# A change to a kernel

A Trainium2 kernel in Tile. Each change is traced through the code before it is run; then its result is given, and at the end why.

## The inputs

From the reference program:

~~~python
D_MODEL = 4096
BATCH = 1
SEQ = 512
DEPTH = 1
N_MIXERS = 2
HEAD_DIM = 64
N_Q_HEADS = D_MODEL // HEAD_DIM
N_KV_HEADS = N_Q_HEADS // 8
GROUP = N_Q_HEADS // N_KV_HEADS
ATTN_INNER = N_Q_HEADS * HEAD_DIM
KV_DIM = N_KV_HEADS * HEAD_DIM
ATTN_IN_COLS = 2 * ATTN_INNER + 2 * KV_DIM
WINDOW = 128
BLOCK = 128
CONV_INNER = D_MODEL
CONV_WIDTH = 31
CONV_IN_COLS = 3 * CONV_INNER
N_ATTN_LAYERS = (DEPTH + N_MIXERS - 1) // N_MIXERS
N_CONV_LAYERS = DEPTH // N_MIXERS
EPS = 1e-5
kernel_name = "hybrid_swa_sink_conformer_conv"
_drawn_inputs = setup_inputs
def setup_inputs(seed: int = 0) -> dict:
    key = jax.random.key(seed)
    ks = jax.random.split(key, 18)
    nrm = jax.random.normal
    NA, NC = N_ATTN_LAYERS, N_CONV_LAYERS
    return {
        "x": nrm(ks[0], (BATCH, SEQ, D_MODEL), jnp.float32),
        "norm_g": 1.0 + 0.01 * nrm(ks[1], (DEPTH, D_MODEL), jnp.float32),
        "attn_w_in": nrm(ks[2], (NA, D_MODEL, ATTN_IN_COLS), jnp.float32) * D_MODEL ** -0.5,
        "attn_b_in": 0.01 * nrm(ks[3], (NA, ATTN_IN_COLS), jnp.float32),
        "attn_sinks": 0.5 * nrm(ks[4], (NA, N_Q_HEADS), jnp.float32),
        "attn_w_out": nrm(ks[5], (NA, ATTN_INNER, D_MODEL), jnp.float32) * ATTN_INNER ** -0.5,
        "attn_b_out": 0.01 * nrm(ks[6], (NA, D_MODEL), jnp.float32),
        "conv_w_in": nrm(ks[7], (NC, D_MODEL, CONV_IN_COLS), jnp.float32) * D_MODEL ** -0.5,
        "conv_b_in": 0.01 * nrm(ks[8], (NC, CONV_IN_COLS), jnp.float32),
        "conv_dw_w": nrm(ks[9], (NC, CONV_WIDTH, CONV_INNER), jnp.float32) * CONV_WIDTH ** -0.5,
        "conv_dw_b": 0.01 * nrm(ks[10], (NC, CONV_INNER), jnp.float32),
        "conv_ln_g": 1.0 + 0.01 * nrm(ks[11], (NC, CONV_INNER), jnp.float32),
        "conv_ln_b": 0.01 * nrm(ks[12], (NC, CONV_INNER), jnp.float32),
        "conv_w_out": nrm(ks[13], (NC, CONV_INNER, D_MODEL), jnp.float32) * CONV_INNER ** -0.5,
        "conv_b_out": 0.01 * nrm(ks[14], (NC, D_MODEL), jnp.float32),
        "final_g": 1.0 + 0.01 * nrm(ks[15], (D_MODEL,), jnp.float32),
    }
def setup_inputs(seed=0):
    import zlib
    import numpy as np
    out = dict(_drawn_inputs(seed))
    spreads = {}
    factors = {'norm_g': 8.0,
     'attn_b_in': 8.0,
     'attn_sinks': 64.0,
     'attn_b_out': 200.0,
     'final_g': 180.856}
    for name, (base, spread) in spreads.items():
        noise = np.random.default_rng([zlib.crc32(name.encode()), seed]).standard_normal(out[name].shape)
        drawn = base * np.exp(spread * noise) if base else spread * noise
        out[name] = __import__('jax').numpy.asarray(drawn.astype(out[name].dtype))
    for name, factor in factors.items():
        out[name] = (out[name] * factor).astype(out[name].dtype)
    return out
~~~

## The kernel

This version passes the check below.

~~~python
from contextlib import ExitStack
import concourse.bass as bass
import concourse.tile as tile
from concourse import mybir
from concourse.masks import make_identity
from concourse._compat import with_exitstack
F32 = mybir.dt.float32
F32R = mybir.dt.float32r
I32 = mybir.dt.int32
AF = mybir.ActivationFunctionType
ALU = mybir.AluOpType
AX = mybir.AxisListType
P = 128
D = 4096
S = 512
HD = 64
NH = 64
NG = 8
KT = D // P
NB = S // P
KC = 4
NC = KT // KC
TPG = 9
NT = NG * TPG
CW = 512
NCC = D // CW
EPS = 1e-5
SCALE = HD ** -0.5
BIG = -3.0e38
RAW = 5
WB = 4
@with_exitstack
def hybrid_block_kernel(
    ctx: ExitStack,
    tc: tile.TileContext,
    x: bass.AP,
    xT: bass.AP,
    norm_g: bass.AP,
    w_in: bass.AP,
    b_in: bass.AP,
    sinks: bass.AP,
    w_out: bass.AP,
    b_out: bass.AP,
    final_g: bass.AP,
    out: bass.AP,
):
    nc = tc.nc
    PS = bass.MemoryType.PSUM
    const = ctx.enter_context(tc.tile_pool(name="const", bufs=1))
    ps_m = ctx.enter_context(tc.tile_pool(name="ps_m", bufs=4, space=PS))
    wpool = ctx.enter_context(tc.tile_pool(name="wpool", bufs=1))
    xg = ctx.enter_context(tc.tile_pool(name="xg", bufs=1))
    small = ctx.enter_context(tc.tile_pool(name="small", bufs=1))
    dram = ctx.enter_context(tc.tile_pool(name="dram", bufs=1, space=bass.MemoryType.DRAM))
    ident = const.tile([P, P], F32, name="ident")
    make_identity(nc, ident)
    mask = const.tile([P, 2, P], F32, name="mask")
    nc.gpsimd.memset(mask, 1.0)
    nc.gpsimd.affine_select(
        out=mask, in_=mask, pattern=[[0, 2], [-1, P]], compare_op=ALU.is_ge,
        fill=0.0, base=0, channel_multiplier=1,
    )
    ones = const.tile([P, P], F32, name="ones")
    nc.vector.memset(ones, 1.0)
    gcol = const.tile([P, KT], F32, name="gcol")
    nc.gpsimd.dma_start(gcol, norm_g)
    bcol = const.tile([P, NT], F32, name="bcol")
    nc.gpsimd.dma_start(bcol, b_in)
    sink = const.tile([P, NH], F32, name="sink")
    nc.gpsimd.dma_start(sink, sinks.broadcast_to([P, NH]))
    nsink = const.tile([P, NH], F32, name="nsink")
    nc.vector.tensor_scalar_mul(nsink, sink, -1.0)
    rbc = const.tile([P, S], F32, name="rbc")
    def mm(*a, **k):
        tc.keep_in_program_order(nc.tensor.matmul(*a, **k))
    def tr(*a, **k):
        tc.keep_in_program_order(nc.tensor.transpose(*a, **k))
    clock = [0, 0]
    due = []
    def at(slot, fn):
        due.append((slot, len(due), fn))
    def tick():
        clock[0] += 1
        for item in sorted(d for d in due if d[0] <= clock[0]):
            due.remove(item)
            item[2]()
    gT = dram.tile([KT, P, S], F32, name="gT")
    def split(src, hi, lo):
        nc.scalar.copy(hi, src)
        nc.vector.tensor_tensor(lo, src, hi.bitcast(F32), op=ALU.subtract)
    def rsqrt(v, y, n):
        a = small.tile([P, n], F32, name="rs_a", tag="rs_a", bufs=2)
        nc.scalar.activation(a, v, AF.Sqrt)
        nc.vector.reciprocal(y, a)
        nc.vector.tensor_tensor(a, y, y, op=ALU.mult)
        nc.vector.tensor_tensor(a, a, v, op=ALU.mult)
        nc.vector.tensor_scalar(a, a, -0.5, 1.5, op0=ALU.mult, op1=ALU.add)
        nc.vector.tensor_tensor(y, y, a, op=ALU.mult)
    def load_w(src):
        raw = wpool.tile([P, CW], F32, name="raw", tag="raw", bufs=RAW)
        nc.sync.dma_start(raw, src)
        hi = wpool.tile([P, CW], F32R, name="whi", tag="whi", bufs=WB)
        lo = wpool.tile([P, CW], F32R, name="wlo", tag="wlo", bufs=WB)
        split(raw, hi, lo)
        return hi, lo
    HS = S // 2
    KG = 8
    gs = {}
    yacc = [None, None]
    def load_g(half, kc):
        gh = xg.tile([P, KG, HS], F32R, name=f"gh{half}_{kc}", tag="hi", bufs=8)
        gl = xg.tile([P, KG, HS], F32R, name=f"gl{half}_{kc}", tag="lo", bufs=8)
        gs[half, kc] = gh, gl
        for j in range(0, KG, 2):
            raw = wpool.tile([P, 2, HS], F32, name="graw", tag="raw", bufs=RAW)
            kt = kc * KG + j
            nc.sync.dma_start(
                raw, gT[kt:kt + 2, :, half * HS:(half + 1) * HS].rearrange("k p s -> p k s")
            )
            split(raw, gh[:, j:j + 2, :], gl[:, j:j + 2, :])
    def mm_out(half, cc):
        for tb in range(2):
            yacc[tb] = ps_m.tile([P, CW], F32, name="acc")
        for kt in range(KT):
            if kt == 18 and (half, cc) == (0, 0):
                load_g(0, 3)
            if kt == 8 and half == 0 and 2 <= cc < 6:
                load_g(1, cc - 2)
            wh, wl = load_w(w_out[cc, kt])
            for tb in range(2):
                ts = slice(tb * P, (tb + 1) * P)
                h, l = (t[:, kt % KG, ts] for t in gs[half, kt // KG])
                mm(yacc[tb], h, wh, start=(kt == 0), stop=False)
                mm(yacc[tb], h, wl, start=False, stop=False)
                mm(yacc[tb], l, wh, start=False, stop=(kt == KT - 1))
            if kt % 2:
                tick()
    with ExitStack() as ph:
        att = ph.enter_context(tc.tile_pool(name="att", bufs=1))
        ps_s = ph.enter_context(tc.tile_pool(name="ps_s", bufs=2, space=PS))
        ps_t = ph.enter_context(tc.tile_pool(name="ps_t", bufs=1, space=PS))
        ps_o = ph.enter_context(tc.tile_pool(name="ps_o", bufs=1, space=PS))
        xh = [None] * NC
        xl = [None] * NC
        def load_x(kc):
            xh[kc] = xg.tile([P, KC, S], F32R, name=f"xh{kc}", tag="hi", bufs=8)
            xl[kc] = xg.tile([P, KC, S], F32R, name=f"xl{kc}", tag="lo", bufs=8)
            for j in range(KC):
                kt = kc * KC + j
                raw = wpool.tile([P, S], F32, name="xraw", tag="raw", bufs=RAW)
                nc.sync.dma_start(raw, xT[kt])
                nc.scalar.activation(xh[kc][:, j, :], raw, AF.Copy, scale=gcol[:, kt:kt + 1])
                nc.vector.scalar_tensor_tensor(
                    xl[kc][:, j, :], raw, gcol[:, kt:kt + 1], xh[kc][:, j, :].bitcast(F32),
                    op0=ALU.mult, op1=ALU.subtract,
                )
        def mm_chunk(acc, t, kc):
            wh, wl = load_w(w_in[t, kc])
            for j in range(KC):
                h, l = wh[:, j * P:(j + 1) * P], wl[:, j * P:(j + 1) * P]
                xhj, xlj = xh[kc][:, j, :], xl[kc][:, j, :]
                mm(acc, h, xhj, start=(kc == 0 and j == 0), stop=False)
                mm(acc, h, xlj, start=False, stop=False)
                mm(acc, l, xhj, start=False, stop=(kc == NC - 1 and j == KC - 1))
        def scaled(acc, tag="tmp"):
            t = att.tile([P, S], F32, name=tag, tag=tag, bufs=2)
            nc.vector.tensor_tensor(t, acc, rbc, op=ALU.mult)
            return t
        def norm_row():
            W = 512
            ssq = small.tile([P, NB, D // W], F32, name="ssq")
            for b in range(NB):
                for c in range(D // W):
                    xr = att.tile([P, W], F32, name="xr", tag="tmp", bufs=2)
                    nc.gpsimd.dma_start(xr, x[b * P:(b + 1) * P, c * W:(c + 1) * W])
                    nc.scalar.activation(xr, xr, AF.Square, accum_out=ssq[:, b, c:c + 1])
            v = small.tile([P, NB], F32, name="v4")
            nc.vector.tensor_reduce(v, ssq, axis=AX.X, op=ALU.add)
            nc.vector.tensor_scalar(v, v, 1.0 / D, EPS, op0=ALU.mult, op1=ALU.add)
            r = small.tile([P, NB], F32, name="r4")
            rsqrt(v, r, NB)
            pr = ps_t.tile([P, S], F32, name="pr", tag="pt")
            for b in range(NB):
                rb = small.tile([P, P], F32, name="rb", tag="rb", bufs=2)
                nc.vector.tensor_scalar_mul(rb, ones, r[:, b:b + 1])
                mm(pr[:, b * P:(b + 1) * P], rb, ident, start=True, stop=True)
            nc.vector.tensor_copy(rbc, pr)
        def kv_tile(g, acc):
            t = g * TPG
            b = bcol[:, t:t + 1]
            tmp = scaled(acc)
            kh = att.tile([P, S], F32R, name="kh", tag="kh", bufs=1)
            kl = att.tile([P, S], F32R, name="kl", tag="kl", bufs=1)
            nc.scalar.activation(kh[0:HD], tmp[0:HD], AF.Identity, bias=b[0:HD])
            nc.vector.scalar_tensor_tensor(
                kl[0:HD], tmp[0:HD], b[0:HD], kh[0:HD].bitcast(F32), op0=ALU.add, op1=ALU.subtract
            )
            nc.scalar.copy(kh[HD:P], kh[0:HD].bitcast(F32))
            nc.vector.tensor_copy(kl[HD:P], kl[0:HD].bitcast(F32))
            vT = att.tile([P, S], F32, name="vT", tag="tmp", bufs=2)
            nc.scalar.activation(vT[HD:P], tmp[HD:P], AF.Identity, bias=b[HD:P])
            vv = att.tile([P, NB, 2, HD], F32R, name="vv", tag="vv", bufs=2)
            def values():
                pv = ps_t.tile([P, NB, HD], F32, name="pv", tag="pt")
                for n in range(NB):
                    tr(pv[:, n, :], vT[HD:P, n * P:(n + 1) * P], ident[HD:P, HD:P])
                nc.scalar.copy(vv[:, :, 0, :], pv)
                nc.vector.tensor_tensor(
                    vv[:, :, 1, :], pv, vv[:, :, 0, :].bitcast(F32), op=ALU.subtract
                )
            at(clock[0] + 2, values)
            return kh, kl, vv
        def q_tile(g, p, acc):
            t = g * TPG + 1 + 2 * p
            b = bcol[:, t:t + 1]
            tmp = scaled(acc)
            q2 = att.tile([P, 2, S], F32R, name="q2", tag="q2", bufs=2)
            lo, hi = slice(0, HD), slice(HD, P)
            for h, own, other in ((0, lo, hi), (1, hi, lo)):
                nc.scalar.activation(q2[own, h, :], tmp[own], AF.Identity, bias=b[own])
                nc.vector.scalar_tensor_tensor(
                    q2[other, h, :], tmp[own], b[own], q2[own, h, :].bitcast(F32),
                    op0=ALU.add, op1=ALU.subtract,
                )
            return q2
        def scores(g, p, n, q2, kh, kl):
            hh = g * NG + 2 * p
            ps = ps_s.tile([P, 2, 2, P], F32, name="ps")
            for h in range(2):
                qb = q2[:, h, n * P:(n + 1) * P]
                o = ps[:, h, :, :] if n else ps[:, h, 1, :]
                ks = slice((n - 1) * P, (n + 1) * P) if n else slice(0, P)
                mm(o, qb, kh[:, ks], start=True, stop=False)
                mm(o, qb, kl[:, ks], start=False, stop=True)
            sm = ps[:, :, 0, :]
            if n == 0:
                nc.vector.memset(sm, BIG)
            nc.vector.copy_predicated(sm, mask.bitcast(I32), ps[:, :, 1, :])
            nm = small.tile([P, 2], F32, name="nm", tag="nm", bufs=3)
            nc.vector.tensor_reduce(nm, sm, axis=AX.X, op=ALU.max, negate=True)
            nc.vector.scalar_tensor_tensor(
                nm, nm, SCALE, nsink[:, hh:hh + 2], op0=ALU.mult, op1=ALU.min
            )
            es = small.tile([P, 2], F32, name="es", tag="es", bufs=3)
            nc.vector.tensor_tensor(es, nm, sink[:, hh:hh + 2], op=ALU.add)
            pr = att.tile([P, 2, P], F32, name="prob", tag="prob", bufs=3)
            den = small.tile([P, 2], F32, name="den", tag="den", bufs=3)
            for h in range(2):
                nc.scalar.activation(
                    pr[:, h, :], ps[:, h, 0, :], AF.Exp, bias=nm[:, h:h + 1], scale=SCALE,
                    accum_out=den[:, h:h + 1],
                )
            nc.scalar.activation(es, es, AF.Exp)
            nc.vector.tensor_tensor(den, den, es, op=ALU.add)
            nc.vector.reciprocal(den, den)
            for h in range(2):
                nc.vector.tensor_scalar_mul(pr[:, h, :], pr[:, h, :], den[:, h:h + 1])
            return pr
        def turn(n, pr):
            pt = ps_t.tile([P, 2, P], F32, name="pt", tag="pt")
            for h in range(2):
                tr(pt[:, h, :], pr[:, h, :], ident)
            ph_ = att.tile([P, 2, P], F32R, name="ph", tag="ph", bufs=2)
            pl_ = att.tile([P, 2, P], F32, name="pl", tag="pl", bufs=2)
            nc.scalar.copy(ph_, pt)
            nc.vector.tensor_tensor(pl_, pt, ph_.bitcast(F32), op=ALU.subtract)
            parts = []
            for cur in ((True, False) if n else (True,)):
                for src in (ph_.bitcast(F32), pl_):
                    w = att.tile([P, 2, P], F32R, name="pw", tag="pw", bufs=8)
                    nc.gpsimd.affine_select(
                        out=w, in_=src, fill=0.0,
                        pattern=[[0, 2], [1 if cur else -1, P]],
                        compare_op=ALU.is_ge if cur else ALU.is_gt,
                        base=0, channel_multiplier=-1 if cur else 1,
                    )
                    parts.append((n if cur else n - 1, w))
            return parts
        def attend(po, parts, vv):
            for i, (blk, w) in enumerate(parts):
                mm(po, vv[:, blk, :, :], w, start=(i == 0), stop=(i == len(parts) - 1))
        LAG, STEP = 2, 3
        def pair(g, p, q2, kh, kl, vv, then):
            o = att.tile([P, S], F32, name="o", tag="o", bufs=2)
            lo, hi = slice(0, HD), slice(HD, P)
            po = [None]
            def first(n):
                pr = scores(g, p, n, q2, kh, kl)
                at(clock[0] + LAG, lambda: second(n, pr))
            def second(n, pr):
                parts = turn(n, pr)
                at(clock[0] + LAG, lambda: third(n, parts))
            def third(n, parts):
                if n % 2 == 0:
                    po[0] = ps_o.tile([P, 2, 2, P], F32, name="po")
                attend(po[0][:, n % 2], parts, vv)
                if n % 2 == 0:
                    return
                ov = o.rearrange("p (m n q) -> p m n q", m=NB // 2, q=P)[:, n // 2]
                for h, own, other in ((0, lo, hi), (1, hi, lo)):
                    ot = att.tile([P, 2, P], F32, name="ot", tag="ot", bufs=2)
                    nc.scalar.copy(ot[own], po[0][other, :, h, :])
                    nc.vector.tensor_tensor(ov[own], po[0][own, :, h, :], ot[own], op=ALU.add)
                if n == NB - 1:
                    then(o)
            for n in range(NB):
                clock[1] = max(clock[1] + STEP, clock[0] + LAG)
                at(clock[1], lambda n=n: first(n))
        def gate(g, p, acc):
            t = g * TPG + 2 + 2 * p
            z = scaled(acc, "z")
            nc.scalar.activation(z, z, AF.Silu, bias=bcol[:, t:t + 1])
            return z
        def finish(g, p, o, z):
            nc.vector.tensor_tensor(o, o, z, op=ALU.mult)
            nc.gpsimd.dma_start(gT[g * 4 + p], o)
        class Group:
            pass
        def evacuate(t, acc):
            g, i = divmod(t, TPG)
            if i == 0:
                st.kv = kv_tile(g, acc)
                return
            p = (i - 1) // 2
            have = st.have.setdefault(t - (i - 1) % 2, {})
            def both(**k):
                have.update(k)
                if len(have) == 2:
                    finish(g, p, have["o"], have["z"])
            if i % 2:
                pair(g, p, q_tile(g, p, acc), *st.kv, lambda o: both(o=o))
            else:
                both(z=gate(g, p, acc))
        st = Group()
        st.have = {}
        NPRE = 4
        accs = [ps_m.tile([P, S], F32, name="acc") for _ in range(NPRE)]
        for kc in range(NC):
            load_x(kc)
            for t in range(NPRE):
                mm_chunk(accs[t], t, kc)
        norm_row()
        for t in range(NPRE):
            evacuate(t, accs[t])
        for t in range(NPRE, NT):
            acc = ps_m.tile([P, S], F32, name="acc")
            for kc in range(NC):
                mm_chunk(acc, t, kc)
                if t == NT - 1 and 0 < kc < 4:
                    load_g(0, kc - 1)
                tick()
            evacuate(t, acc)
        mm_out(0, 0)
        while due:
            tick()
    outp = ctx.enter_context(tc.tile_pool(name="outp", bufs=1))
    for half in range(2):
        ys = [outp.tile([P, D], F32, name=f"y{tb}", tag="y", bufs=2) for tb in range(2)]
        ssq = [small.tile([P, NCC], F32, name=f"sq{tb}", tag="sq", bufs=4) for tb in range(2)]
        for cc in range(NCC):
            cs = slice(cc * CW, (cc + 1) * CW)
            bo = outp.tile([P, CW], F32, name="bo", tag="bo", bufs=2)
            nc.gpsimd.dma_start(bo, b_out[:, cs].broadcast_to([P, CW]))
            fg = outp.tile([P, CW], F32, name="fg", tag="fg", bufs=2)
            nc.gpsimd.dma_start(fg, final_g[:, cs].broadcast_to([P, CW]))
            xbs = []
            for tb in range(2):
                r0 = half * HS + tb * P
                xb = outp.tile([P, CW], F32, name="xb", tag="xb", bufs=3)
                nc.gpsimd.dma_start(xb, x[r0:r0 + P, cs])
                nc.gpsimd.tensor_tensor(xb, xb, bo, op=ALU.add)
                xbs.append(xb)
            if (half, cc) != (0, 0):
                mm_out(half, cc)
            for tb in range(2):
                y = ys[tb][:, cs]
                nc.vector.tensor_tensor(xbs[tb], yacc[tb], xbs[tb], op=ALU.add)
                nc.vector.tensor_tensor(y, xbs[tb], fg, op=ALU.mult)
                nc.scalar.activation(
                    xbs[tb], xbs[tb], AF.Square, accum_out=ssq[tb][:, cc:cc + 1]
                )
        for tb in range(2):
            r0 = half * HS + tb * P
            v = small.tile([P, 1], F32, name="v1", tag="v1", bufs=2)
            nc.vector.tensor_reduce(v, ssq[tb], axis=AX.X, op=ALU.add)
            nc.vector.tensor_scalar(v, v, 1.0 / D, EPS, op0=ALU.mult, op1=ALU.add)
            r = small.tile([P, 1], F32, name="r1", tag="r1", bufs=2)
            rsqrt(v, r, 1)
            for c in range(4):
                cs = slice(c * (D // 4), (c + 1) * (D // 4))
                if c % 2:
                    nc.scalar.mul(ys[tb][:, cs], ys[tb][:, cs], r)
                else:
                    nc.vector.tensor_scalar_mul(ys[tb][:, cs], ys[tb][:, cs], r)
                nc.sync.dma_start(out[r0:r0 + P, cs], ys[tb][:, cs])
def _columns():
    cols = []
    for g in range(NG):
        cols += range(D + g * HD, D + (g + 1) * HD)
        cols += range(D + NG * HD + g * HD, D + NG * HD + (g + 1) * HD)
        for p in range(4):
            c = g * 512 + p * P
            cols += range(c, c + P)
            cols += range(D + 2 * NG * HD + c, D + 2 * NG * HD + c + P)
    return cols
def kernel(x, norm_g, attn_w_in, attn_b_in, attn_sinks, attn_w_out, attn_b_out, final_g, **_):
    import numpy as np
    import concourse.bacc as bacc
    from concourse.bass_utils import run_bass_kernel_spmd
    cols = _columns()
    x2 = np.ascontiguousarray(x[0])
    w = np.asarray(attn_w_in)[0][:, cols]
    arrays = {
        "x": x2,
        "xT": np.ascontiguousarray(x2.T).reshape(KT, P, S),
        "norm_g": np.ascontiguousarray(np.asarray(norm_g)[0].reshape(KT, P).T),
        "w_in": np.ascontiguousarray(
            w.reshape(NC, KC, P, NT, P).transpose(3, 0, 2, 1, 4)
        ).reshape(NT, NC, P, KC * P),
        "b_in": np.ascontiguousarray(np.asarray(attn_b_in)[0][cols].reshape(NT, P).T),
        "sinks": np.ascontiguousarray(np.asarray(attn_sinks)[0])[None],
        "w_out": np.ascontiguousarray(
            np.asarray(attn_w_out)[0].reshape(KT, P, NCC, CW).transpose(2, 0, 1, 3)
        ),
        "b_out": np.ascontiguousarray(np.asarray(attn_b_out)[0])[None],
        "final_g": np.ascontiguousarray(final_g)[None],
    }
    nc = bacc.Bacc("TRN2", target_bir_lowering=False, num_devices=1)
    args = [
        nc.dram_tensor(f"in_{k}", a.shape, mybir.dt.from_np(a.dtype), kind="ExternalInput").ap()
        for k, a in arrays.items()
    ]
    y = nc.dram_tensor("out_y", (S, D), F32, kind="ExternalOutput").ap()
    with tile.TileContext(nc, schedule_with_timeline_sim=True) as tc:
        hybrid_block_kernel(tc, *args, y)
    r = run_bass_kernel_spmd(nc, [{f"in_{k}": a for k, a in arrays.items()}], core_ids=[0])
    return r.results[0]["out_y"].reshape(1, S, D)
~~~

## The check

Each version is built for the chip and then run in the instruction-level simulator with its race detector on. The run must end, and the outputs must be finite and agree with the reference within bounds. A version can fail by a data race, a semaphore race, a deadlock, NaN or inf, wrong values, a read of memory that it has not written, or a refusal by the build. The simulator fills memory that was never written with NaN and refuses most reads of bytes that still belong to an earlier tile. Tile gives a tile its slot at its first write; tiles of one tag take their slots in the order in which the code first writes them, while other ready work may be reordered; a deadlock over slots is found when the kernel is built.

## Change 1, to the kernel above

~~~diff
--- before.py
+++ after.py
@@ -22,13 +22,16 @@
 NC = KT // KC
 TPG = 9
 NT = NG * TPG
+QH = P // 2
+TILES = ("kv", "q0", "q1", "z0", "q2", "z1", "q3", "z2", "z3")
 CW = 512
 NCC = D // CW
 EPS = 1e-5
 SCALE = HD ** -0.5
 BIG = -3.0e38
-RAW = 5
+RAW = 6
 WB = 4
+HOLD = 16
 @with_exitstack
 def hybrid_block_kernel(
     ctx: ExitStack,
@@ -54,22 +57,30 @@
     dram = ctx.enter_context(tc.tile_pool(name="dram", bufs=1, space=bass.MemoryType.DRAM))
     ident = const.tile([P, P], F32, name="ident")
     make_identity(nc, ident)
-    mask = const.tile([P, 2, P], F32, name="mask")
+    mask = const.tile([P, 2, QH], F32, name="mask")
     nc.gpsimd.memset(mask, 1.0)
-    nc.gpsimd.affine_select(
-        out=mask, in_=mask, pattern=[[0, 2], [-1, P]], compare_op=ALU.is_ge,
-        fill=0.0, base=0, channel_multiplier=1,
-    )
-    ones = const.tile([P, P], F32, name="ones")
-    nc.vector.memset(ones, 1.0)
+    for h in range(2):
+        rows = mask[h * QH:(h + 1) * QH]
+        nc.gpsimd.affine_select(
+            out=rows, in_=rows, pattern=[[0, 2], [-1, QH]], compare_op=ALU.is_ge,
+            fill=0.0, base=0, channel_multiplier=1,
+        )
+    one = const.tile([P, 1], F32, name="one")
+    nc.vector.memset(one, 0.0)
+    nc.scalar.activation(one, one, AF.Exp)
     gcol = const.tile([P, KT], F32, name="gcol")
-    nc.gpsimd.dma_start(gcol, norm_g)
+    nc.sync.dma_start(gcol, norm_g)
     bcol = const.tile([P, NT], F32, name="bcol")
     nc.gpsimd.dma_start(bcol, b_in)
-    sink = const.tile([P, NH], F32, name="sink")
-    nc.gpsimd.dma_start(sink, sinks.broadcast_to([P, NH]))
-    nsink = const.tile([P, NH], F32, name="nsink")
+    sink = const.tile([P, NH // 2], F32, name="sink")
+    for h in range(2):
+        nc.gpsimd.dma_start(
+            sink[h * QH:(h + 1) * QH], sinks[h:h + 1].broadcast_to([QH, NH // 2])
+        )
+    nsink = const.tile([P, NH // 2], F32, name="nsink")
     nc.vector.tensor_scalar_mul(nsink, sink, -1.0)
+    nbcol = const.tile([P, NT], F32, name="nbcol")
+    nc.vector.tensor_scalar_mul(nbcol, bcol, -1.0)
     rbc = const.tile([P, S], F32, name="rbc")
     def mm(*a, **k):
         tc.keep_in_program_order(nc.tensor.matmul(*a, **k))
@@ -106,35 +117,35 @@
     HS = S // 2
     KG = 8
     gs = {}
-    yacc = [None, None]
-    def load_g(half, kc):
-        gh = xg.tile([P, KG, HS], F32R, name=f"gh{half}_{kc}", tag="hi", bufs=8)
-        gl = xg.tile([P, KG, HS], F32R, name=f"gl{half}_{kc}", tag="lo", bufs=8)
-        gs[half, kc] = gh, gl
-        for j in range(0, KG, 2):
-            raw = wpool.tile([P, 2, HS], F32, name="graw", tag="raw", bufs=RAW)
-            kt = kc * KG + j
-            nc.sync.dma_start(
-                raw, gT[kt:kt + 2, :, half * HS:(half + 1) * HS].rearrange("k p s -> p k s")
+    def load_g(half, i):
+        kc, j = divmod(2 * i, KG)
+        if j == 0:
+            gs[half, kc] = (
+                xg.tile([P, KG, HS], F32R, name=f"gh{half}_{kc}", tag="hi", bufs=8),
+                xg.tile([P, KG, HS], F32R, name=f"gl{half}_{kc}", tag="lo", bufs=8),
             )
-            split(raw, gh[:, j:j + 2, :], gl[:, j:j + 2, :])
-    def mm_out(half, cc):
-        for tb in range(2):
-            yacc[tb] = ps_m.tile([P, CW], F32, name="acc")
+        gh, gl = gs[half, kc]
+        raw = wpool.tile([P, 2, HS], F32, name="graw", tag="raw", bufs=RAW)
+        kt = 2 * i
+        nc.sync.dma_start(
+            raw, gT[kt:kt + 2, :, half * HS:(half + 1) * HS].rearrange("k p s -> p k s")
+        )
+        split(raw, gh[:, j:j + 2, :], gl[:, j:j + 2, :])
+    def mm_out(half, cc, beside=None):
+        acc = [ps_m.tile([P, CW], F32, name="acc") for _ in range(2)]
         for kt in range(KT):
-            if kt == 18 and (half, cc) == (0, 0):
-                load_g(0, 3)
-            if kt == 8 and half == 0 and 2 <= cc < 6:
-                load_g(1, cc - 2)
+            for fn in (beside or {}).get(kt, ()):
+                fn()
             wh, wl = load_w(w_out[cc, kt])
             for tb in range(2):
-                ts = slice(tb * P, (tb + 1) * P)
-                h, l = (t[:, kt % KG, ts] for t in gs[half, kt // KG])
-                mm(yacc[tb], h, wh, start=(kt == 0), stop=False)
-                mm(yacc[tb], h, wl, start=False, stop=False)
-                mm(yacc[tb], l, wh, start=False, stop=(kt == KT - 1))
-            if kt % 2:
-                tick()
+                mm_block(acc[tb], half, kt, tb, wh, wl)
+        return acc
+    def mm_block(acc, half, kt, tb, wh, wl):
+        ts = slice(tb * P, (tb + 1) * P)
+        h, l = (t[:, kt % KG, ts] for t in gs[half, kt // KG])
+        mm(acc, h, wh, start=(kt == 0), stop=False)
+        mm(acc, h, wl, start=False, stop=False)
+        mm(acc, l, wh, start=False, stop=(kt == KT - 1))
     with ExitStack() as ph:
         att = ph.enter_context(tc.tile_pool(name="att", bufs=1))
         ps_s = ph.enter_context(tc.tile_pool(name="ps_s", bufs=2, space=PS))
@@ -166,14 +177,13 @@
             t = att.tile([P, S], F32, name=tag, tag=tag, bufs=2)
             nc.vector.tensor_tensor(t, acc, rbc, op=ALU.mult)
             return t
+        ssq = small.tile([P, NB, NC], F32, name="ssq")
+        def squares(b, c):
+            W = D // NC
+            xr = att.tile([P, W], F32, name="xr", tag="tmp", bufs=2)
+            nc.gpsimd.dma_start(xr, x[b * P:(b + 1) * P, c * W:(c + 1) * W])
+            nc.scalar.activation(xr, xr, AF.Square, accum_out=ssq[:, b, c:c + 1])
         def norm_row():
-            W = 512
-            ssq = small.tile([P, NB, D // W], F32, name="ssq")
-            for b in range(NB):
-                for c in range(D // W):
-                    xr = att.tile([P, W], F32, name="xr", tag="tmp", bufs=2)
-                    nc.gpsimd.dma_start(xr, x[b * P:(b + 1) * P, c * W:(c + 1) * W])
-                    nc.scalar.activation(xr, xr, AF.Square, accum_out=ssq[:, b, c:c + 1])
             v = small.tile([P, NB], F32, name="v4")
             nc.vector.tensor_reduce(v, ssq, axis=AX.X, op=ALU.add)
             nc.vector.tensor_scalar(v, v, 1.0 / D, EPS, op0=ALU.mult, op1=ALU.add)
@@ -181,10 +191,11 @@
             rsqrt(v, r, NB)
             pr = ps_t.tile([P, S], F32, name="pr", tag="pt")
             for b in range(NB):
-                rb = small.tile([P, P], F32, name="rb", tag="rb", bufs=2)
-                nc.vector.tensor_scalar_mul(rb, ones, r[:, b:b + 1])
+                rb = att.tile([P, 2, P], F32, name="rb", tag="prob", bufs=3)[:, 0]
+                nc.vector.tensor_copy(rb, r[:, b:b + 1].to_broadcast([P, P]))
                 mm(pr[:, b * P:(b + 1) * P], rb, ident, start=True, stop=True)
             nc.vector.tensor_copy(rbc, pr)
+        NW = S // QH + 1
         def kv_tile(g, acc):
             t = g * TPG
             b = bcol[:, t:t + 1]
@@ -197,90 +208,106 @@
             )
             nc.scalar.copy(kh[HD:P], kh[0:HD].bitcast(F32))
             nc.vector.tensor_copy(kl[HD:P], kl[0:HD].bitcast(F32))
-            vT = att.tile([P, S], F32, name="vT", tag="tmp", bufs=2)
-            nc.scalar.activation(vT[HD:P], tmp[HD:P], AF.Identity, bias=b[HD:P])
-            vv = att.tile([P, NB, 2, HD], F32R, name="vv", tag="vv", bufs=2)
-            def values():
-                pv = ps_t.tile([P, NB, HD], F32, name="pv", tag="pt")
-                for n in range(NB):
-                    tr(pv[:, n, :], vT[HD:P, n * P:(n + 1) * P], ident[HD:P, HD:P])
-                nc.scalar.copy(vv[:, :, 0, :], pv)
-                nc.vector.tensor_tensor(
-                    vv[:, :, 1, :], pv, vv[:, :, 0, :].bitcast(F32), op=ALU.subtract
-                )
-            at(clock[0] + 2, values)
-            return kh, kl, vv
+            vT = att.tile([P, QH + S + QH], F32, name="vT", tag="vT", bufs=1)
+            nc.gpsimd.memset(vT[HD:P, 0:QH], 0.0)
+            nc.gpsimd.memset(vT[HD:P, QH + S:], 0.0)
+            nc.scalar.activation(vT[HD:P, QH:QH + S], tmp[HD:P], AF.Identity, bias=b[HD:P])
+            vv = att.tile([P, NW, 2, HD], F32R, name="vv", tag="vv", bufs=1)
+            vw = att.tile([P, NW - 1, 2, HD], F32R, name="vw", tag="vw", bufs=1)
+            def values(m0, m1):
+                pv = ps_t.tile([P, m1 - m0, HD], F32, name="pv", tag="pt")
+                for m in range(m0, m1):
+                    tr(pv[:, m - m0, :], vT[HD:P, m * QH:m * QH + P], ident[HD:P, HD:P])
+                hi, lo = (vv[:, m0:m1, i, :] for i in range(2))
+                nc.scalar.copy(hi, pv)
+                nc.vector.tensor_tensor(lo, pv, hi.bitcast(F32), op=ALU.subtract)
+            def twice():
+                nc.gpsimd.tensor_copy(vw[0:QH], vv[0:QH, 1:].bitcast(F32))
+                nc.gpsimd.tensor_copy(vw[QH:P], vv[QH:P, :NW - 1].bitcast(F32))
+            at(clock[0] + 1, lambda: values(0, 5))
+            at(clock[0] + 2, lambda: (values(5, NW), twice()))
+            return kh, kl, vv, vw
         def q_tile(g, p, acc):
-            t = g * TPG + 1 + 2 * p
+            t = g * TPG + TILES.index(f"q{p}")
             b = bcol[:, t:t + 1]
             tmp = scaled(acc)
-            q2 = att.tile([P, 2, S], F32R, name="q2", tag="q2", bufs=2)
+            q2 = att.tile([P, S // QH, 2, QH], F32R, name="q2", tag="q2", bufs=2)
+            tv = tmp.rearrange("p (u q) -> p u q", q=QH)
             lo, hi = slice(0, HD), slice(HD, P)
             for h, own, other in ((0, lo, hi), (1, hi, lo)):
-                nc.scalar.activation(q2[own, h, :], tmp[own], AF.Identity, bias=b[own])
+                nc.scalar.activation(q2[own, :, h, :], tv[own], AF.Identity, bias=b[own])
                 nc.vector.scalar_tensor_tensor(
-                    q2[other, h, :], tmp[own], b[own], q2[own, h, :].bitcast(F32),
+                    q2[other, :, h, :], tv[own], b[own], q2[own, :, h, :].bitcast(F32),
                     op0=ALU.add, op1=ALU.subtract,
                 )
             return q2
         def scores(g, p, n, q2, kh, kl):
-            hh = g * NG + 2 * p
-            ps = ps_s.tile([P, 2, 2, P], F32, name="ps")
-            for h in range(2):
-                qb = q2[:, h, n * P:(n + 1) * P]
-                o = ps[:, h, :, :] if n else ps[:, h, 1, :]
-                ks = slice((n - 1) * P, (n + 1) * P) if n else slice(0, P)
-                mm(o, qb, kh[:, ks], start=True, stop=False)
-                mm(o, qb, kl[:, ks], start=False, stop=True)
-            sm = ps[:, :, 0, :]
+            hh = slice(g * 4 + p, g * 4 + p + 1)
+            ps = ps_s.tile([P, 2, QH + P], F32, name="ps")
+            for u in range(2):
+                t0 = n * P + u * QH
+                k0 = max(t0 - P, 0)
+                o = ps[:, u, k0 - (t0 - P):]
+                qb = q2[:, 2 * n + u]
+                mm(o, qb, kh[:, k0:t0 + QH], start=True, stop=False)
+                mm(o, qb, kl[:, k0:t0 + QH], start=False, stop=True)
             if n == 0:
-                nc.vector.memset(sm, BIG)
-            nc.vector.copy_predicated(sm, mask.bitcast(I32), ps[:, :, 1, :])
+                for u in range(2):
+                    nc.vector.memset(ps[:, u, 0:P - u * QH], BIG)
+            nc.vector.copy_predicated(ps[:, :, 0:QH], mask.bitcast(I32), ps[:, :, P:])
             nm = small.tile([P, 2], F32, name="nm", tag="nm", bufs=3)
-            nc.vector.tensor_reduce(nm, sm, axis=AX.X, op=ALU.max, negate=True)
-            nc.vector.scalar_tensor_tensor(
-                nm, nm, SCALE, nsink[:, hh:hh + 2], op0=ALU.mult, op1=ALU.min
+            nc.vector.tensor_reduce(nm, ps[:, :, 0:P], axis=AX.X, op=ALU.max, negate=True)
+            nc.vector.tensor_scalar(
+                nm, nm, SCALE, nsink[:, hh], op0=ALU.mult, op1=ALU.min
             )
             es = small.tile([P, 2], F32, name="es", tag="es", bufs=3)
-            nc.vector.tensor_tensor(es, nm, sink[:, hh:hh + 2], op=ALU.add)
             pr = att.tile([P, 2, P], F32, name="prob", tag="prob", bufs=3)
             den = small.tile([P, 2], F32, name="den", tag="den", bufs=3)
-            for h in range(2):
+            for u in range(2):
                 nc.scalar.activation(
-                    pr[:, h, :], ps[:, h, 0, :], AF.Exp, bias=nm[:, h:h + 1], scale=SCALE,
-                    accum_out=den[:, h:h + 1],
+                    pr[:, u, :], ps[:, u, 0:P], AF.Exp, bias=nm[:, u:u + 1], scale=SCALE,
+                    accum_out=den[:, u:u + 1],
                 )
-            nc.scalar.activation(es, es, AF.Exp)
+            nc.scalar.activation(es, nm, AF.Exp, bias=sink[:, hh])
             nc.vector.tensor_tensor(den, den, es, op=ALU.add)
             nc.vector.reciprocal(den, den)
-            for h in range(2):
-                nc.vector.tensor_scalar_mul(pr[:, h, :], pr[:, h, :], den[:, h:h + 1])
+            for u in range(2):
+                nc.vector.tensor_scalar_mul(pr[:, u, :], pr[:, u, :], den[:, u:u + 1])
             return pr
         def turn(n, pr):
             pt = ps_t.tile([P, 2, P], F32, name="pt", tag="pt")
-            for h in range(2):
-                tr(pt[:, h, :], pr[:, h, :], ident)
-            ph_ = att.tile([P, 2, P], F32R, name="ph", tag="ph", bufs=2)
-            pl_ = att.tile([P, 2, P], F32, name="pl", tag="pl", bufs=2)
-            nc.scalar.copy(ph_, pt)
-            nc.vector.tensor_tensor(pl_, pt, ph_.bitcast(F32), op=ALU.subtract)
-            parts = []
-            for cur in ((True, False) if n else (True,)):
-                for src in (ph_.bitcast(F32), pl_):
-                    w = att.tile([P, 2, P], F32R, name="pw", tag="pw", bufs=8)
-                    nc.gpsimd.affine_select(
-                        out=w, in_=src, fill=0.0,
-                        pattern=[[0, 2], [1 if cur else -1, P]],
-                        compare_op=ALU.is_ge if cur else ALU.is_gt,
-                        base=0, channel_multiplier=-1 if cur else 1,
-                    )
-                    parts.append((n if cur else n - 1, w))
-            return parts
-        def attend(po, parts, vv):
-            for i, (blk, w) in enumerate(parts):
-                mm(po, vv[:, blk, :, :], w, start=(i == 0), stop=(i == len(parts) - 1))
+            for u in range(2):
+                tr(pt[:, u, :], pr[:, u, :], ident)
+            wh = att.tile([P, 2, P], F32R, name="wh", tag="wh", bufs=2)
+            wl = att.tile([P, 2, P], F32R, name="wl", tag="wl", bufs=2)
+            ww = att.tile([P, 2, P], F32R, name="ww", tag="ww", bufs=2)
+            lo, hi = slice(0, QH), slice(QH, P)
+            nc.scalar.copy(wh, pt)
+            nc.vector.tensor_tensor(wl, pt, wh.bitcast(F32), op=ALU.subtract)
+            def keep(out, src, own):
+                nc.gpsimd.affine_select(
+                    out=out, in_=src.bitcast(F32), fill=0.0,
+                    pattern=[[0, 4], [1 if own else -1, QH]],
+                    compare_op=ALU.is_ge if own else ALU.is_gt,
+                    base=0, channel_multiplier=-1 if own else 1,
+                )
+            keep(ww[lo], wh[lo], True)
+            keep(ww[hi], wl[lo], True)
+            if n:
+                keep(wh[lo], wh[lo], False)
+                keep(wl[lo], wl[lo], False)
+            return wh, wl, ww
+        def attend(po, n, parts, vv, vw):
+            wh, wl, ww = parts
+            for u in range(2):
+                m = 2 * n + u
+                o = po[:, u]
+                if m:
+                    mm(o, vv[:, m - 1, :, :], wh[:, u], start=True, stop=False)
+                    mm(o, vv[:, m - 1, :, :], wl[:, u], start=False, stop=False)
+                mm(o, vw[:, m, :, :], ww[:, u], start=(m == 0), stop=True)
         LAG, STEP = 2, 3
-        def pair(g, p, q2, kh, kl, vv, then):
+        def pair(g, p, q2, kh, kl, vv, vw, then):
             o = att.tile([P, S], F32, name="o", tag="o", bufs=2)
             lo, hi = slice(0, HD), slice(HD, P)
             po = [None]
@@ -293,73 +320,101 @@
             def third(n, parts):
                 if n % 2 == 0:
                     po[0] = ps_o.tile([P, 2, 2, P], F32, name="po")
-                attend(po[0][:, n % 2], parts, vv)
+                attend(po[0][:, n % 2], n, parts, vv, vw)
                 if n % 2 == 0:
                     return
-                ov = o.rearrange("p (m n q) -> p m n q", m=NB // 2, q=P)[:, n // 2]
+                ov = o.rearrange("p (m u q) -> p m u q", m=NB // 2, q=QH)[:, n // 2]
+                pq = po[0].rearrange("p n u (h q) -> p (n u) h q", h=2)
                 for h, own, other in ((0, lo, hi), (1, hi, lo)):
-                    ot = att.tile([P, 2, P], F32, name="ot", tag="ot", bufs=2)
-                    nc.scalar.copy(ot[own], po[0][other, :, h, :])
-                    nc.vector.tensor_tensor(ov[own], po[0][own, :, h, :], ot[own], op=ALU.add)
+                    ot = att.tile([P, 4, QH], F32, name="ot", tag="ot", bufs=2)
+                    nc.scalar.copy(ot[own], pq[other, :, h, :])
+                    nc.vector.tensor_tensor(ov[own], pq[own, :, h, :], ot[own], op=ALU.add)
                 if n == NB - 1:
                     then(o)
             for n in range(NB):
                 clock[1] = max(clock[1] + STEP, clock[0] + LAG)
                 at(clock[1], lambda n=n: first(n))
         def gate(g, p, acc):
-            t = g * TPG + 2 + 2 * p
+            t = g * TPG + TILES.index(f"z{p}")
             z = scaled(acc, "z")
-            nc.scalar.activation(z, z, AF.Silu, bias=bcol[:, t:t + 1])
+            e = att.tile([P, S], F32, name="e", tag="tmp", bufs=2)
+            nc.scalar.activation(e, z, AF.Exp, scale=-1.0, bias=nbcol[:, t:t + 1])
+            nc.gpsimd.tensor_scalar_add(z, z, bcol[:, t:t + 1])
+            nc.vector.tensor_scalar_add(e, e, one)
+            nc.vector.reciprocal(e, e)
+            nc.gpsimd.tensor_tensor(z, z, e, op=ALU.mult)
             return z
         def finish(g, p, o, z):
             nc.vector.tensor_tensor(o, o, z, op=ALU.mult)
             nc.gpsimd.dma_start(gT[g * 4 + p], o)
-        class Group:
-            pass
+        kv = [None]
+        have = {}
+        def both(g, p, **k):
+            got = have.setdefault((g, p), {})
+            got.update(k)
+            if len(got) == 2:
+                finish(g, p, got["o"], got["z"])
         def evacuate(t, acc):
             g, i = divmod(t, TPG)
-            if i == 0:
-                st.kv = kv_tile(g, acc)
+            if TILES[i] == "kv":
+                kv[0] = kv_tile(g, acc)
                 return
-            p = (i - 1) // 2
-            have = st.have.setdefault(t - (i - 1) % 2, {})
-            def both(**k):
-                have.update(k)
-                if len(have) == 2:
-                    finish(g, p, have["o"], have["z"])
-            if i % 2:
-                pair(g, p, q_tile(g, p, acc), *st.kv, lambda o: both(o=o))
+            p = int(TILES[i][1])
+            if TILES[i][0] == "q":
+                pair(g, p, q_tile(g, p, acc), *kv[0], lambda o: both(g, p, o=o))
             else:
-                both(z=gate(g, p, acc))
-        st = Group()
-        st.have = {}
+                both(g, p, z=gate(g, p, acc))
         NPRE = 4
         accs = [ps_m.tile([P, S], F32, name="acc") for _ in range(NPRE)]
+        rows = [(b, c) for b in range(NB) for c in range(NC)]
         for kc in range(NC):
             load_x(kc)
+            if kc == NC - 1:
+                norm_row()
             for t in range(NPRE):
                 mm_chunk(accs[t], t, kc)
-        norm_row()
-        for t in range(NPRE):
-            evacuate(t, accs[t])
+                if kc == NC - 1:
+                    evacuate(t, accs[t])
+                elif kc:
+                    for _ in range(2):
+                        if rows:
+                            squares(*rows.pop(0))
         for t in range(NPRE, NT):
             acc = ps_m.tile([P, S], F32, name="acc")
             for kc in range(NC):
                 mm_chunk(acc, t, kc)
-                if t == NT - 1 and 0 < kc < 4:
-                    load_g(0, kc - 1)
+                if t == NT - 1 and kc:
+                    load_g(0, 2 * kc - 2)
+                    load_g(0, 2 * kc - 1)
                 tick()
             evacuate(t, acc)
-        mm_out(0, 0)
         while due:
             tick()
     outp = ctx.enter_context(tc.tile_pool(name="outp", bufs=1))
+    def scale_out(half, tb, y, sq, pieces):
+        r0 = half * HS + tb * P
+        r = small.tile([P, 1], F32, name="r1", tag="r1", bufs=2)
+        def root():
+            v = small.tile([P, 1], F32, name="v1", tag="v1", bufs=2)
+            nc.vector.tensor_reduce(v, sq, axis=AX.X, op=ALU.add)
+            nc.vector.tensor_scalar(v, v, 1.0 / D, EPS, op0=ALU.mult, op1=ALU.add)
+            rsqrt(v, r, 1)
+        def piece(i):
+            w = D // pieces
+            c = slice(i * w, (i + 1) * w)
+            if i % 3 == 1:
+                nc.scalar.mul(y[:, c], y[:, c], r)
+            else:
+                nc.vector.tensor_scalar_mul(y[:, c], y[:, c], r)
+            nc.sync.dma_start(out[r0:r0 + P, c], y[:, c])
+        return [root] + [lambda i=i: piece(i) for i in range(pieces)]
+    later = []
     for half in range(2):
         ys = [outp.tile([P, D], F32, name=f"y{tb}", tag="y", bufs=2) for tb in range(2)]
-        ssq = [small.tile([P, NCC], F32, name=f"sq{tb}", tag="sq", bufs=4) for tb in range(2)]
-        for cc in range(NCC):
+        sq = [small.tile([P, NCC], F32, name=f"sq{tb}", tag="sq", bufs=4) for tb in range(2)]
+        def bring(cc):
             cs = slice(cc * CW, (cc + 1) * CW)
-            bo = outp.tile([P, CW], F32, name="bo", tag="bo", bufs=2)
+            bo = outp.tile([P, CW], F32, name="bo", tag="bo", bufs=1)
             nc.gpsimd.dma_start(bo, b_out[:, cs].broadcast_to([P, CW]))
             fg = outp.tile([P, CW], F32, name="fg", tag="fg", bufs=2)
             nc.gpsimd.dma_start(fg, final_g[:, cs].broadcast_to([P, CW]))
@@ -370,38 +425,68 @@
                 nc.gpsimd.dma_start(xb, x[r0:r0 + P, cs])
                 nc.gpsimd.tensor_tensor(xb, xb, bo, op=ALU.add)
                 xbs.append(xb)
-            if (half, cc) != (0, 0):
-                mm_out(half, cc)
+            return fg, xbs
+        def land(tb, cc, acc, fg, xb):
+            y = ys[tb][:, cc * CW:(cc + 1) * CW]
+            nc.vector.tensor_tensor(xb, acc, xb, op=ALU.add)
+            nc.scalar.activation(y, xb, AF.Square, accum_out=sq[tb][:, cc:cc + 1])
+            nc.vector.tensor_tensor(y, xb, fg, op=ALU.mult)
+        last = half == 1
+        for cc in range(NCC - last):
+            fg, xbs = bring(cc)
+            beside = {}
+            if half == 0 and cc == 0:
+                beside = {4: [lambda: load_g(0, 14)], 14: [lambda: load_g(0, 15)]}
+            elif half == 0:
+                for j, kt in enumerate((3, 13, 23)):
+                    i = 3 * (cc - 1) + j
+                    if i < KT // 2:
+                        beside[kt] = [lambda i=i: load_g(1, i)]
+            elif cc == 0:
+                beside = {1 + 3 * i: [fn] for i, fn in enumerate(later)}
+            elif cc == NCC - 2:
+                held = {}
+                def hold(kt):
+                    i, j = divmod(kt - HOLD, 4)
+                    if j == 0:
+                        held[i] = (
+                            xg.tile([P, 4, CW], F32R, name=f"wh{i}", tag="hi", bufs=8),
+                            xg.tile([P, 4, CW], F32R, name=f"wl{i}", tag="lo", bufs=8),
+                        )
+                    raw = wpool.tile([P, CW], F32, name="raw", tag="raw", bufs=RAW)
+                    nc.sync.dma_start(raw, w_out[NCC - 1, kt])
+                    split(raw, *(w[:, j, :] for w in held[i]))
+                beside = {2 * i: [lambda kt=HOLD + i: hold(kt)] for i in range(KT - HOLD)}
+            acc = mm_out(half, cc, beside)
             for tb in range(2):
-                y = ys[tb][:, cs]
-                nc.vector.tensor_tensor(xbs[tb], yacc[tb], xbs[tb], op=ALU.add)
-                nc.vector.tensor_tensor(y, xbs[tb], fg, op=ALU.mult)
-                nc.scalar.activation(
-                    xbs[tb], xbs[tb], AF.Square, accum_out=ssq[tb][:, cc:cc + 1]
-                )
+                land(tb, cc, acc[tb], fg, xbs[tb])
+        if not last:
+            for tb in range(2):
+                fns = scale_out(half, tb, ys[tb], sq[tb], 4)
+                later += fns
+            continue
+        fg, xbs = bring(NCC - 1)
+        acc = [ps_m.tile([P, CW], F32, name="acc") for _ in range(2)]
+        for kt in range(HOLD):
+            wh, wl = load_w(w_out[NCC - 1, kt])
+            for tb in range(2):
+                mm_block(acc[tb], half, kt, tb, wh, wl)
         for tb in range(2):
-            r0 = half * HS + tb * P
-            v = small.tile([P, 1], F32, name="v1", tag="v1", bufs=2)
-            nc.vector.tensor_reduce(v, ssq[tb], axis=AX.X, op=ALU.add)
-            nc.vector.tensor_scalar(v, v, 1.0 / D, EPS, op0=ALU.mult, op1=ALU.add)
-            r = small.tile([P, 1], F32, name="r1", tag="r1", bufs=2)
-            rsqrt(v, r, 1)
-            for c in range(4):
-                cs = slice(c * (D // 4), (c + 1) * (D // 4))
-                if c % 2:
-                    nc.scalar.mul(ys[tb][:, cs], ys[tb][:, cs], r)
-                else:
-                    nc.vector.tensor_scalar_mul(ys[tb][:, cs], ys[tb][:, cs], r)
-                nc.sync.dma_start(out[r0:r0 + P, cs], ys[tb][:, cs])
+            for kt in range(HOLD, KT):
+                i, j = divmod(kt - HOLD, 4)
+                wh, wl = (w[:, j, :] for w in held[i])
+                mm_block(acc[tb], half, kt, tb, wh, wl)
+            land(tb, NCC - 1, acc[tb], fg, xbs[tb])
+            for fn in scale_out(half, tb, ys[tb], sq[tb], 8):
+                fn()
 def _columns():
     cols = []
     for g in range(NG):
         cols += range(D + g * HD, D + (g + 1) * HD)
         cols += range(D + NG * HD + g * HD, D + NG * HD + (g + 1) * HD)
-        for p in range(4):
-            c = g * 512 + p * P
+        for name in TILES[1:]:
+            c = g * 512 + int(name[1]) * P + (D + 2 * NG * HD if name[0] == "z" else 0)
             cols += range(c, c + P)
-            cols += range(D + 2 * NG * HD + c, D + 2 * NG * HD + c + P)
     return cols
 def kernel(x, norm_g, attn_w_in, attn_b_in, attn_sinks, attn_w_out, attn_b_out, final_g, **_):
     import numpy as np
@@ -418,7 +503,7 @@
             w.reshape(NC, KC, P, NT, P).transpose(3, 0, 2, 1, 4)
         ).reshape(NT, NC, P, KC * P),
         "b_in": np.ascontiguousarray(np.asarray(attn_b_in)[0][cols].reshape(NT, P).T),
-        "sinks": np.ascontiguousarray(np.asarray(attn_sinks)[0])[None],
+        "sinks": np.ascontiguousarray(np.asarray(attn_sinks)[0].reshape(NH // 2, 2).T),
         "w_out": np.ascontiguousarray(
             np.asarray(attn_w_out)[0].reshape(KT, P, NCC, CW).transpose(2, 0, 1, 3)
         ),
~~~

### Trace

1. The diff, in order:
- Constants: `QH` = 64, `TILES`, `RAW` 5 to 6, `HOLD` = 16.
- Const pool: `mask` [128,2,64]; `one` replaces `ones`; `sink`/`nsink` [128,32]; new `nbcol`.
- `load_g` becomes one pair of k-tiles per call; `mm_out` takes `beside` and returns its accumulators; `mm_block` is split out.
- `squares` is issued among the preload chunks; `rb` moves to tag `prob`.
- `kv_tile`: `vT` gets its own tag (640 columns, bufs=1), `vv` becomes [128,9,2,64] with bufs 2 to 1, `vw` is new (bufs=1), and the values come in two callbacks.
- `q_tile`, `scores`, `turn`, `attend`: the two heads share the 128 partitions, in units of 64 queries.
- `gate` uses Exp and reciprocal. Tile order becomes kv q0 q1 z0 q2 z1 q3 z2 z3.
- The tail: `scale_out` pieces deferred to `later`, `bring`, `land`, `hold` on tags `hi`/`lo`; host arrays follow.

2. SBUF total, since the pools are full.
- const 512+512+32+128+288+128+128+288+2048 = 4064.
- wpool 6·2048+8·2048 = 28672. xg 16·8192 = 131072.
- att: tmp 4096, z 4096, kh+kl 4096, vT 2560, vv 4608, vw 4096, q2 8192, prob 3072, wh+wl+ww 6144, o 4096, ot 2048 = 47104.
- small: ssq 128, v4 and r4 64, rs_a 64, nm/es/den 288, sq 128, r1 and v1 128 = 800.
- Sum 211712, against about 212,800. It fits by about 1,100. `outp` needs 32768+2048+4096+6144 = 45056, below the att space it follows.

3. Head packing. Is the sink on partition h·64+q the right one? The host gives `reshape(NH // 2, 2).T`, so row h, column g*4+p is head 2(4g+p)+h, and `hh` selects that column. Scores for unit u cover keys t0-128 to t0+63 in columns 0..191. Columns 128..191 replace 0..63 where q >= k. For n=0, u=0 the memset covers columns 0..127 and the matmuls write 128..191; for u=1 the memset covers 0..63 and the matmuls 64..191. Every column read has a writer.

4. Range in `gate`. `norm_g` is scaled by 8, so z has a spread near 8. Even near 45, `Exp` of -z-b stays around 1e19, and its reciprocal is finite. `es` takes nm+sink, at most 0 because nm is the min with -sink. Both remain finite.

5. The clock over the first group, by hand. No tick occurs during the preload, so evacuations 0..3 run at clock 0.
- kv: `at(clock[0] + 1, ...)` gives callbacks at 1 and 2.
- q0: `clock[1] = max(clock[1] + STEP, clock[0] + LAG)` gives firsts at 3, 6, 9, 12. q1: 15, 18, 21, 24.
- t=4 (q2) is evacuated at 8: 27, 30, 33, 36. t=6 (q3) at 24: 39, 42, 45, 48.
- t=9, the kv tile of group 1, is evacuated after 6·8 = 48 ticks.
Each `second` comes 2 ticks after its first, and each `third` 4 after.

6. The `q2` tag has two slots, and the third tile is written at clock 8 while q0 is still to be read at ticks 9 and 12. Does that lock? The new write waits for those score matmuls. They need only `kh`, `kl`, a `ps` slot and old q2 data. `scaled` has already freed the accumulator of t=4, and one `tmp` slot remains. The firsts can proceed, so this is delay only.

7. `kh`/`kl`, bufs=1. Group 1 writes them in the evacuation after tick 48. The last group-0 `scores`, first(3) of q3, runs inside tick 48, before it. No later reader of the old tile exists, so the order holds.

8. `vv`/`vw`, bufs=1. Who still reads group 0's after tick 48? For q3, third(2) is at 49 and third(3) at 52. Group 1's callbacks are at 49 and 50. The sorted entries at tick 49 are third(2) with index 1, then `values(0, 5)` with index 2. At tick 50, second(3) has index 1 and the `values(5, NW)` callback index 3. Emission order is therefore:
- tick 49: attend for n=2, then `pv` is allocated in `ps_t` tag "pt" and five transposes fill it; `nc.scalar.copy(hi, pv)` is the first write of group 1's `vv`.
- tick 50: `turn(3)` takes `pt` on the same tag "pt" and transposes into it.
- tick 52: `attend` for n=3 reads group 0's `vv` and `vw`.

9. Can the copy at tick 49 get its slot? `vv` has one slot, and its release waits on all accessors of the old tile, the matmuls of tick 52 among them. Those matmuls read `wh`, `wl`, `ww`, which come from `pt` of tick 50. `ps_t` was opened with bufs=1, and the first transpose into `pt` is its first write, so it needs `pv` released. `pv` is released only when its readers are done: the copy to `hi` and the subtract to `lo`, both writing the new `vv`. The ring is: copy waits for the `vv` slot, that slot for attend at 52, attend for `pt`, `pt` for `pv`, `pv` for the copy.

10. Does reordering open the ring? Tiles of tag "pt" are first written in code order, so `pt` cannot overtake `pv`. `mm` and `tr` both use `keep_in_program_order`, so the PE cannot move the transposes of tick 50 or attend of tick 52 ahead of the values' transposes. Every edge is a data, slot or program-order edge; none depends on timing. With two `vv` slots the copy would not wait; the changed line gives one.

11. Is it only this group? In steady state, with q0 evacuated at T, q3's firsts are at T+42..T+51 and its last third at T+55, while the next kv tile comes at T+64. Later groups are clear. The first group is compressed, since kv, q0, q1 and z0 all evacuate at clock 0 and the next kv comes at 48 against a third at 52. One ring suffices.

12. Remaining places, briefly. `load_g(0, 0..13)` reads k-tiles 0..27, groups 0..6, all finished before t=71; 14 and 15 follow the drained `due`. Ten `later` functions sit at kt 1..28, before the `land` that first writes half 1's `y`. `hold` takes four `hi` and four `lo` slots; half 0's four of each are dead by then. `squares` needs 32 calls, and kc 1..6 offer 48.

13. Weighing. Arithmetic, space and tail show no fault. The ring at ticks 49 to 52 is present on every schedule and would be met while slots are assigned, before any simulation. The forecast is a deadlock over `vv` and the single "pt" slot.

Verdict before the run: it deadlocks (chance of passing: 4 in 100).

### Result

The version deadlocked.

~~~text
DeadlockException: Deadlock detected!
Tile vT_4624 (needed by I-4625, InstMemset from kernel.py::212) is waiting for a slot of tag 'vT' (without tag= or offset=, a tile's tag is its name) of pool 'att' (bufs=1); all of that tag's slots are held by vT_2543.
Tile vv_2547 (needed by I-2581, InstTensorCopy from kernel.py::222) is waiting for a slot of tag 'vv' (without tag= or offset=, a tile's tag is its name) of pool 'att' (bufs=1); all of that tag's slots are held by vv_913.
Tile pt_2601 (needed by I-2602, InstMatmult from kernel.py::88) is waiting for a slot of tag 'pt' (without tag= or offset=, a tile's tag is its name) of pool 'ps_t' (bufs=1); all of that tag's slots are held by pv_2575.
Tile whi_2710 (needed by I-2712, InstTensorCopy from kernel.py::100) is waiting for a slot of tag 'whi' (without tag= or offset=, a tile's tag is its name) of pool 'wpool' (bufs=4); all of that tag's slots are held by whi_2624, whi_2642, whi_2674, whi_2692.
Tile raw_2856 (needed by I-2857, InstDMACopy from kernel.py::112) is waiting for a slot of tag 'raw' (without tag= or offset=, a tile's tag is its name) of pool 'wpool' (bufs=6); all of that tag's slots are held by raw_2708, raw_2726, raw_2753, raw_2771, raw_2810, raw_2828.
If the tiles on a line above must be live at the same time, raise bufs= for their tag or give some of them another tag.
  line 519, in kernel: with tile.TileContext(nc, schedule_with_timeline_sim=True) as tc:
~~~

## Trying a fix

Step 9 found this ring: vv_2547, needed by the TensorCopy I-2581, waits for vv_913, and pt_2601, needed by I-2602, waits for pv_2575. The values must follow tick 52's attend; another 4608-byte vv slot exceeds the about 1,100 bytes left.

~~~diff
--- before.py
+++ after.py
@@ -225,6 +225,6 @@
                 nc.gpsimd.tensor_copy(vw[0:QH], vv[0:QH, 1:].bitcast(F32))
                 nc.gpsimd.tensor_copy(vw[QH:P], vv[QH:P, :NW - 1].bitcast(F32))
-            at(clock[0] + 1, lambda: values(0, 5))
-            at(clock[0] + 2, lambda: (values(5, NW), twice()))
+            at(clock[0] + 5, lambda: values(0, 5))
+            at(clock[0] + 6, lambda: (values(5, NW), twice()))
             return kh, kl, vv, vw
         def q_tile(g, p, acc):
~~~

Group 0's values come at ticks 5 and 6, before its first attend at 7. Group 1's come at 53 and 54, after the last old attend at 52 and before its own first at 62. Later groups keep a wider gap. Space is unchanged, and no entries of due tie. vT lives longer but is free before the next kv tile. The remaining risk is a hidden fault in the rewritten packing or tail. Chance of passing: 88 in 100.

The patched version passed the check.

The run confirms that the later callbacks close the ring, with `RAW = 6`, the packing and both one-slot tags kept; the patched version was not run on a chip. It cures the fault at its order. "The values must follow tick 52's attend" is too strong for `values(0, 5)`: by the code, its transposes need only follow tick 50's `turn`. It holds for `values(5, NW)`, whose `pv` waits in the single "pt" slot for the first copy, and so for that attend, which the program order of the PE must then put first. The patch gives up four ticks of lead in every group and holds `vT` longer. No other place needs mending.

## Why change 1 failed

The deciding rule is that a slot frees only after all accessors of its old tile; the message shows which tile waits for which slot, and the code gives the edges between them. The passing kernel had `vv` with `bufs=2`, so group 1's values could be evacuated while group 0's were still to be read, and the single "pt" slot came free.

On a chip. The build stops while the instructions are being ordered, so no program exists and nothing reaches a chip.

The trace in hindsight. Steps 8 and 9 decided it, and they hold. The recount agrees: firsts at 39, 42, 45, 48; tie indices 1 and 2, then 1 and 3; 211712 bytes. Step 11's T+55 against T+64 also holds. The result settles step 10's doubt that reordering might open the ring. The patched version keeps `bufs=1` for both `vv` and `vw`, which fits step 11's finding that later groups are clear.

To carry over. When a change cuts a tag to one slot in a software-scheduled loop, tabulate the ticks of each group, a compressed first one included: the old tile's last reader must be emitted before the new tile's first write, or at least need nothing that the new write holds, such as a single PSUM slot.
